# A change to a kernel

A Trainium2 kernel in raw Bass. Each change is traced through the code before it is run; then its result is given, and at the end why.

## The inputs

From the reference program:

~~~python
D_MODEL = 1024
BATCH = 1
SEQ = 1024
DEPTH = 2
DEC_BATCH = 8
DEC_SEQ = 4
PAST_LEN = 2048
PAGE_SIZE = 128
HEAD_DIM = 64
A_HEADS = 4
A_KV_HEADS = 2
IDX_HEADS = 4
IDX_DIM = 64
TOPK_MAX = 256
Q_BLOCK = 128
B_HEADS = 4
B_DK = 64
B_DV = 64
C_HEADS = 4
C_PATTERNS = ((128, 1), (512, 4), (2048, 16))
C_MAX_WINDOW = 2048
D_HEADS = 4
RET_DECAY_BASE = 5.0
ROPE_BASE = 10000.0
LIN_CHUNK = 64
N_BUCKETS = 32
MAX_DISTANCE = 2048
D_FF = -(-8 * D_MODEL // (3 * 256)) * 256
EPS = 1e-6
NEG_BIG = -1e30
F_FLOOR = 1e-30
D_IN = sum(w for _, w in IN_SPLITS)
MIX_WIDTH = (A_HEADS + C_HEADS + D_HEADS) * HEAD_DIM + B_HEADS * B_DV
kernel_name = 'hymba_style_dsa_hgrn2_dilated_retention_step'
F32 = jnp.float32
_drawn_inputs = setup_inputs
def setup_inputs(seed: int = 0) -> dict:
    key = jax.random.key(seed)
    ks = jax.random.split(key, 20)
    n_pages = PAST_LEN // PAGE_SIZE
    n_used = DEC_BATCH * n_pages
    n_pool = n_used + (n_used + 3) // 4
    c_buf = min(C_MAX_WINDOW, PAST_LEN)
    nrm = lambda k, shape, s: s * jax.random.normal(k, shape, F32)
    page_table = jax.random.permutation(ks[7], n_pool)[:n_used].reshape(DEC_BATCH, n_pages).astype(jnp.int32)
    return {
        'x_prompt': nrm(ks[0], (BATCH, SEQ, D_MODEL), 1.0),
        'x_sample': nrm(ks[1], (DEC_BATCH, DEC_SEQ, D_MODEL), 1.0),
        'cache_a_kv': nrm(ks[2], (DEPTH, n_pool, PAGE_SIZE, 2, A_KV_HEADS, HEAD_DIM), 1.0),
        'cache_a_kidx': nrm(ks[3], (DEPTH, n_pool, PAGE_SIZE, IDX_DIM), 1.0),
        'cache_c_kv': nrm(ks[4], (DEPTH, DEC_BATCH, c_buf, 2, C_HEADS, HEAD_DIM), 1.0),
        'state_hgrn': nrm(ks[5], (DEPTH, DEC_BATCH, B_HEADS, B_DK, B_DV), 1.0),
        'state_ret': nrm(ks[6], (DEPTH, DEC_BATCH, D_HEADS, HEAD_DIM, HEAD_DIM), 1.0),
        'page_table': page_table,
        'norm_mix': 1.0 + nrm(ks[8], (DEPTH, D_MODEL), 0.05),
        'w_in': nrm(ks[9], (DEPTH, D_MODEL, D_IN), D_MODEL ** -0.5),
        'hgrn_lb_logits': nrm(ks[10], (DEPTH, B_HEADS * B_DK), 1.0),
        'hgrn_norm': 1.0 + nrm(ks[11], (DEPTH, B_DV), 0.05),
        'rel_bias': nrm(ks[12], (N_BUCKETS, A_HEADS + C_HEADS), 0.1),
        'w_out': nrm(ks[13], (DEPTH, MIX_WIDTH, D_MODEL), MIX_WIDTH ** -0.5),
        'norm_ffn': 1.0 + nrm(ks[14], (DEPTH, D_MODEL), 0.05),
        'w_gate': nrm(ks[15], (DEPTH, D_MODEL, D_FF), D_MODEL ** -0.5),
        'w_up': nrm(ks[16], (DEPTH, D_MODEL, D_FF), D_MODEL ** -0.5),
        'w_down': nrm(ks[17], (DEPTH, D_FF, D_MODEL), D_FF ** -0.5),
        'norm_final': 1.0 + nrm(ks[18], (D_MODEL,), 0.05),
    }
def setup_inputs(seed=0):
    import zlib
    import numpy as np
    out = dict(_drawn_inputs(seed))
    spreads = {}
    factors = {'rel_bias': 4.374}
    for name, (base, spread) in spreads.items():
        noise = np.random.default_rng([zlib.crc32(name.encode()), seed]).standard_normal(out[name].shape)
        drawn = base * np.exp(spread * noise) if base else spread * noise
        out[name] = jnp.asarray(drawn.astype(out[name].dtype))
    for name, factor in factors.items():
        out[name] = (out[name] * factor).astype(out[name].dtype)
    return out
~~~

## The kernel

This version passes the check below. Parts that the changes do not touch are left out, as marked.

~~~python
from contextlib import ExitStack
import math
import numpy as np
import concourse.bass as bass
from concourse import mybir
F32 = mybir.dt.float32
F32R = mybir.dt.float32r
BF16 = mybir.dt.bfloat16
U32 = mybir.dt.uint32
I32 = mybir.dt.int32
ALU = mybir.AluOpType
ACT = mybir.ActivationFunctionType
AX = mybir.AxisListType.X
P = 128
D = 1024
DEPTH = 2
SEQ = 1024
NB, NT = 8, 4
NS = NB * NT
TT = SEQ + NS
KR = D // P
NCH, CW = 3, TT // 3
TILES = SEQ // P
PAST, PAGE, NPAGE, POOL = 2048, 128, 16, 160
E = 64
# ... lines 26 to 33 left out
CK = 896
CW_KEYS = CK + NS
SLOT = 8 * 132
NSLOT = 4
J_A, J_B, J_CV, J_C, J_D, J_OUT, J_GU = 0, 7, 15, 17, 21, 29, 37
# ... lines 39 to 46 left out
C_ONES, C_BD = _take(P), _take(P)
# ... lines 48 to 61 left out
XO, MIX, AQ, AV, BI, CR, CV, SC, SS, QZA, WORK = (
    0, 8448, 16896, 20064, 21252, 23556, 27780, 30084, 35332, 34308, 37412)
SQ, ACC, VAR = (33664, 8448), (35776, 10560), (33664, 11616)
BR, WKEY, IQ, RELU, IQZ, IOWN, FLAGS = 0, 6336, 8448, 11616, 13664, 14176, 11616
# ... lines 66 to 68 left out
KB = [WKEY, MIX, 14848]
SP, SPT = 10560, 12672
LOG = [10560, SC]
PTB = [14656, SC + 4096]
OSB = [QZA, SC + 6144]
BIAS = [[WKEY, SS], [0, 2048]]
# ... lines 75 to 85 stand in the diff
CPT = [SC + 6528 + j * P for j in range(6)] + [AQ - P, BI - 132]
COS, SIN_T, DEC = BI, BI + TT, SC + 6528
NDV, DOWN = 20992, 29504
STAGE = [10496, 34308, 34308 + 9 * P]
STAGED = [0, 0, 1, 2, 1, 2, 1, 2]
# ... lines 91 to 95 left out
HT = SIL + 3 * CW
INIT, LSUM, LDIL, LOWN = 14000, QZA, SC, SC + 4 * 384
SCO = [0, 384, 896, 1536, 2304, 3200]
def build(nc, xT, wjobs, gains, consts, bits_u, ropet, decays, onehot, linemask, relb, lblog, ptab,
# ... lines 100 to 102 left out
    with ctx:
        def sb(name, shape, dt=F32, stack=ctx):
            return stack.enter_context(nc.sbuf_tensor(name, shape, dt))
        with ExitStack() as once:
            Hn = sb("Hn", [P, KR, TT], F32, once)
            WS = sb("WS", [P, NSLOT, SLOT], F32, once)
            U = sb("U", [P, WORK], F32, once)
# ... lines 110 to 123 left out
        sm = sb("sm", [P, 160])
# ... lines 125 to 128 left out
        PS = ctx.enter_context(nc.psum_tensor("PS", [P, 8, 512], F32))
        PSF = PS[:, :, :].rearrange("p b n -> p (b n)")
        Hnf = Hn[:, :, :].rearrange("p r t -> p (r t)")
# ... lines 132 to 158 left out
        def sem(name):
            s = ctx.enter_context(nc.semaphore(name))
            layer_sems.append(s)
            return s
        nrm_sq, nrm_acc, nrm_sum, nrm_inv, nrm_done = map(
            sem, ("nrm_sq", "nrm_acc", "nrm_sum", "nrm_inv", "nrm_done"))
        pj_ps, pj_ev = sem("pj_ps"), sem("pj_ev")
        pd_ps, pd_ev, pd_in, pd_rot, pd_val, pd_gate = (
            sem(f"pd_{q}") for q in ("ps", "ev", "in", "rot", "val", "gate"))
        pd_st = [sem(f"pd_st{i}") for i in range(3)]
        out_dma, x_out, x_in = sem("out_dma"), sem("x_out"), sem("x_in")
        sc_ps, sc_relu, sc_acc = sem("sc_ps"), sem("sc_relu"), sem("sc_acc")
        iqz0, iqz = sem("iqz0"), sem("iqz")
        ik_in = [sem(f"ik_in{i}") for i in range(4)]
        ss_ps, ss_relu, ss_wsel, ss_sum, ss_done = map(sem, ("ss_ps", "ss_relu", "ss_wsel", "ss_sum", "ss_done"))
        bi_in = [sem("bi_in0"), sem("bi_in1")]
        at_qk, at_add, at_exp, at_rc, at_tr, at_pt, at_pv, at_rb, at_mix = map(
            sem, ("at_qk", "at_add", "at_exp", "at_rc", "at_tr", "at_pt", "at_pv", "at_rb", "at_mix"))
        qz0, qz = sem("qz0"), sem("qz")
        kp_in = [sem("kp_in0"), sem("kp_in1"), sem("kp_in2")]
        vp_in = [sem("vp_in0"), sem("vp_in1"), sem("vp_in2")]
        cb_in = [sem(f"cb_in{i}") for i in range(4)]
        as_l1 = sem("as_l1")
        as_k, as_qk, as_max, as_exp, as_dg, as_tr, as_pt, as_v, as_os, as_ot, as_mix = map(
# ... lines 183 to 189 stand in the diff
            sem, ("g_ready", "g_tr", "g_kn", "g_kv", "g_s", "g_in", "g_vb"))
        g_sin, g_skv, g_sst, g_o, g_sq, g_mean, g_cen, g_inv, g_gate, g_mix = map(
            sem, ("g_sin", "g_skv", "g_sst", "g_o", "g_sq", "g_mean", "g_cen", "g_inv", "g_gate", "g_mix"))
        gu_ps, gu_silu, gu_h = sem("gu_ps"), sem("gu_silu"), sem("gu_h")
        w_split, dn_ps, dn_add = sem("w_split"), sem("dn_ps"), sem("dn_add")
        sbias_in = sem("sbias_in")
        def cst(c, n):
            return CT[:, c:c + n]
        ident = cst(C_ID, P)
        def rows(base, n):
            return U[:, base:base + n * TT].rearrange("p (r t) -> p r t", t=TT)
        aq, iq, br, cr = rows(AQ, 3), rows(IQ, 3), rows(BR, 6), rows(CR, 4)
# ... lines 202 to 204 left out
        dr, zd, gate_d = Hn[:, 0:4, :], Hn[:, 4:8, :], Hn[:, 4:6, :]
        ndv = U[:, NDV:NDV + 2048].rearrange("p (i c) -> p i c", c=256)
        vown = (nbi[0:NS, 8, :], U[0:NS, DOWN:DOWN + 256])
        mixall = rows(MIX, KR)
        mixa, mixb, mixc, mixd = (mixall[:, 2 * m:2 * m + 2, :] for m in range(4))
        kld, qed = Hn[:, 0:2, :], Hn[:, 2:4, :]
        scs = [U[:, SC + SCO[i - 2]:SC + SCO[i - 2] + (i + 1) * P] for i in range(2, TILES)]
# ... lines 212 to 218 left out
        MX, RS, RC = sm[:, 140:144], sm[:, 144:148], sm[:, 148:152]
        WQ = sm[:, 8:44].rearrange("p (i h) -> p i h", h=4)
        WCOL = sm[:, 44:45]
        CNT, NEED, CGT = sm[:, 45:52], sm[:, 52:59], sm[:, 59:66]
        GMIX, GFFN, HG = sm[:, 66:74], sm[:, 74:82], sm[:, 82:83]
        LB, OML, EPSC = sm[:, 83:85], sm[:, 85:87], sm[:, 90:91]
        SMX, SRS, SRC = sm[:, 87:88], sm[:, 88:89], sm[:, 89:90]
        WSEL = sm[:, 96:128]
        THR, CAND, KEEP, SGN = smu[:, 0:7], smu[:, 7:14], smu[:, 14:21], smu[:, 21:28]
        THRF, CANDF = THR.bitcast(F32), CAND.bitcast(F32)
        NRM = ((nrm_sq, nrm_acc, nrm_sum, nrm_inv, 0), (nrm_sq, nrm_acc, nrm_sum, nrm_inv, 1),
# ... lines 230 to 311 left out
        def pages(eng, L, pool_ap, dst, done, n, part=0):
# ... lines 313 to 315 left out
            for p in range(NPAGE):
                o = dst + p * PAGE
                eng.dma_start(U[part:part + pool_ap.shape[1], o:o + PAGE],
                              pool_ap[bass.ds(places[p] + L * POOL, 1)].rearrange("a p n -> (a p) n")
                              ).then_inc(done, 16)
# ... lines 321 to 369 left out
        def _(sp):
# ... lines 371 to 374 left out
            with sp.Fori(0, DEPTH) as L:
# ... lines 376 to 379 left out
                def store(dst, src):
                    sp.dma_start(dst, src).then_inc(out_dma, 16)
# ... lines 382 to 429 left out
                def held(n):
                    return Hnf[:, HK[n % 4]:HK[n % 4] + 2 * CK]
# ... lines 432 to 435 left out
                sp.dma_start(U[64:80, DILB:DILB + CW_KEYS], bdil.rearrange("h t s -> (h t) s")).then_inc(sbias_in, 16)
# ... lines 437 to 444 left out
                sp.wait_ge(g_sst, 1)
# ... lines 446 to 450 left out
                sp.dma_start(U[:, COS:COS + TT], ropet[:, 0:TT]).then_inc(tab_in, 16)
                sp.dma_start(U[:, SIN_T:SIN_T + TT], ropet[:, TT:2 * TT]).then_inc(tab_in, 16)
                for o in range(0, P, 64):
                    for a, z in ((0, 32), (32, 0)):
# ... lines 455 to 461 stand in the diff
                sp.wait_ge(at_mix, 2 * NU)
                sp.dma_start(U[:, SIN:SIN + 1024], lay(sr)).then_inc(st_in, 16)
                sp.dma_start(U[0:NS, DOWN:DOWN + 256].rearrange("p (r c) -> p r c", r=2), dval[0:NS, :, 8 * P:9 * P]
                             ).then_inc(pd_val, 16)
# ... lines 466 to 468 left out
                for r in range(2):
                    sp.dma_start(ndv[:, :, r * P:(r + 1) * P],
                                 dval[:, r, 0:8 * P].rearrange("p (i c) -> p i c", c=P)).then_inc(pd_val, 16)
                sp.wait_ge(as_mix, 2)
# ... lines 473 to 478 stand in the diff
                store(lay(rtS), U[:, SIN:SIN + 1024])
                sp.wait_ge(out_dma, 176)
                sp.wait_ge(layer_done, 4 * (L + 1))
                sp.sem_inc(scrap, 1)
# ... lines 483 to 485 left out
            sp.dma_start(yT, Hn[:, :, :]).then_inc(out_dma, 16)
            sp.wait_ge(out_dma, 16)
        @block.tensor
        def _(pe):
# ... lines 490 to 495 left out
            def norm_sums(which):
                _, acc, done, _, base = NRM[which]
                o = ACC[NRM_AT[which]]
                for c in range(NCH):
                    pe.wait_ge(acc, 9 * base + 6 + c + 1)
                    mm(PS[:, (6 + c) % 8, 0:CW], cst(C_ONES, P), U[:, o + c * CW:o + (c + 1) * CW],
                       start=True, stop=True).then_inc(done, 1)
            def project(L, nos):
                for n in nos:
# ... lines 505 to 510 left out
                    if kind == "T":
                        for c in range(NCH):
                            for k in range(KR):
                                if n == 0 and k % 4 == 0:
                                    pe.wait_ge(nrm_done, 2 * c + k // 4 + 1)
                                i = mm(PS[:, base + c, 0:CW], w[:, k, :], Hn[:, k, c * CW:(c + 1) * CW],
                                       start=k == 0, stop=k == KR - 1)
                    else:
                        for t in range(9):
                            m = P if t < 8 else NS
                            for k in range(KR):
                                i = mm(PS[0:m, base + t // 3, (t % 3) * nc_:(t % 3 + 1) * nc_],
                                       Hn[:, k, t * P:t * P + m], w[:, k, :], start=k == 0, stop=k == KR - 1)
# ... lines 524 to 643 left out
            def sample_a(L):
# ... lines 645 to 716 left out
                pe.wait_ge(as_os, 1)
# ... lines 718 to 754 left out
            def c_values(seqs, bank):
                for n in seqs:
                    mm(PS[lane(n), bank, 0:256], U[0:NS, CPT[7]:CPT[7] + P][:, lane(n)], ncv[0:NS, 8, :],
                       start=True, stop=False, skip_group_check=True)
                for n in seqs:
                    pe.wait_ge(cb_in[n % 4], 16 * (n // 4 + 3))
                for j in range(7):
                    for n in seqs:
                        o = j * 256
                        v = U[:, VC[n - 4] + o:VC[n - 4] + o + 256] if n >= 4 else Hnf[:, HK[n] + o:HK[n] + o + 256]
                        m = mm(PS[lane(n), bank, 0:256], U[:, CPT[j]:CPT[j] + P][:, lane(n)], v,
                               start=False, stop=j == 6, skip_group_check=True)
                        if j == 6:
                            m.then_inc(as_v, 1)
            def c_mix():
                pe.wait_ge(as_os, 3)
# ... lines 771 to 774 left out
            def gla(k, steps):
# ... lines 776 to 838 left out
                else:
                    pe.wait_ge(g_dec, 1)
# ... lines 841 to 866 left out
                if k == 1:
                    pe.wait_ge(g_dec, 2)
# ... lines 869 to 882 left out
                m.then_inc(g_in, 1)
                pe.wait_ge(g_kn, 3 * k + 3)
                pe.wait_ge(g_vb, k + 1)
                for h in range(H):
                    a, r = (h % 2) * 64, h // 2
# ... lines 888 to 899 stand in the diff
                for k in range(n):
                    if ready is not None and k % 4 == 0:
                        pe.wait_ge(nrm_done, ready + k // 4 + 1)
                    wh, wl = w(k)
                    xh, xl = x(k)
# ... lines 905 to 912 left out
            def project_out(L):
                pe.wait_ge(g_inv, 2)
                for m in range(KR):
                    pe.wait_ge(wo_split, m + 1)
                    hi, lo = out_hi(m), WSR[:, (J_OUT + m) % NSLOT, 0:1024]
                    for c in range(NCH):
# ... lines 919 to 921 left out
                        t = slice(c * CW, (c + 1) * CW)
                        for k in range(KR):
# ... lines 924 to 926 left out
                            mm(PS[:, u % 6, 0:CW], hi[:, w], mix_hi(k)[:, t], start=k == 0, stop=False)
                            mm(PS[:, u % 6, 0:CW], hi[:, w], HNHR[:, k, t], start=False, stop=False)
                            i = mm(PS[:, u % 6, 0:CW], lo[:, w], mix_hi(k)[:, t], start=False, stop=k == KR - 1)
                        i.then_inc(wo_ps, 1)
            def ffn_part(f, n):
                for r in range(n):
                    jg, ju = J_GU + 2 * r, J_GU + 2 * r + 1
                    for c in range(NCH):
# ... lines 935 to 938 left out
                        def x(k):
                            return HNHR[:, k, c * CW:(c + 1) * CW], HnR[:, k, c * CW:(c + 1) * CW]
                        for b, j in enumerate((jg, ju)):
                            if c == 0:
                                pe.wait_ge(w_split, f * PJ + 2 * r + b + 1)
                            i = split_products(PS[:, 2 * (t % 3) + b, 0:CW], halves(j), x, KR,
# ... lines 945 to 947 left out
                for m in range(KR):
# ... lines 949 to 952 left out
                    for c in range(NCH):
                        def x(k):
                            o = k * TT + c * CW
                            return HDHR[:, o:o + CW], HDLR[:, o:o + CW]
                        split_products(PS[:, 3 * (m % 2) + c, 0:CW], halves(j), x, n).then_inc(dn_ps, 1)
            norm_sums(2)
            with pe.Fori(0, DEPTH) as L:
# ... lines 960 to 969 left out
                    a = (h // 2) * 64
                    return aq[a:a + 64, 2, o:o + w]
                sample_a(L)
                pe.wait_ge(as_mix, 1)
# ... lines 974 to 989 stand in the diff
                c_values(range(4, NB), 4)
                gla(1, STEPS_D)
                head_mean(1, mixd, (g_o, 2), g_mean, 2)
                head_mean(1, Hn[:, 0:2, :], (g_sq, 2), g_mean, 3)
                project_out(L)
                norm_sums(0)
# ... lines 996 to 1003 left out
        def _(act):
            def copy(out, in_):
                return act.activation(out, in_, ACT.Copy)
# ... lines 1007 to 1011 left out
            def norm_squares(which, ready):
                sq, acc, _, _, base = NRM[which]
                at, tot = SQ[NRM_AT[which]], ACC[NRM_AT[which]]
                for m in range(KR):
                    if m < KR - 1:
                        ready(3 * m + 3)
# ... lines 1018 to 1020 left out
                        act.activation(U[:, o:o + TT], X[:, m, :], ACT.Square).then_inc(sq, 1)
                        continue
                    act.wait_ge(acc, 9 * base + m - 2)
                    for c in range(NCH):
                        ready(3 * m + c + 1)
                        o = at + (m % 2) * TT + c * CW
                        act.activation(U[:, o:o + CW], X[:, m, c * CW:(c + 1) * CW], ACT.Square).then_inc(sq, 1)
            def norm_inverse(which):
                _, _, done, inv, base = NRM[which]
                o = VAR[NRM_AT[which]]
                for c in range(NCH):
                    act.wait_ge(done, NCH * base + c + 1)
                    act.activation(U[:, o + c * CW:o + (c + 1) * CW], PS[:, (6 + c) % 8, 0:CW], ACT.Ln, bias=EPSC,
                                   scale=1.0 / D)
                act.drain()
                for c in range(NCH):
                    v = U[:, o + c * CW:o + (c + 1) * CW]
                    act.activation(v, v, ACT.Exp, scale=-0.5).then_inc(inv, 1)
            norm_squares(2, lambda n: act.wait_ge(x_ld[(n - 1) // 3 // 2], 16))
            act.wait_ge(lb_step, 1)
            act.activation(sm[:, 132:136], sm[:, 132:136], ACT.Exp).then_inc(lb_step, 1)
# ... lines 1042 to 1049 left out
            act.dma_start(bdil[:, :, CK:CW_KEYS], own[4:8]).then_inc(line_tab, 16)
# ... lines 1051 to 1056 left out
            def project(nos):
                for n in nos:
# ... lines 1059 to 1061 left out
                    scale = E ** -0.5 if j in (J_A + 4, J_A + 5, J_C, J_C + 1) else 1.0
# ... lines 1063 to 1066 left out
                    else:
# ... lines 1068 to 1071 left out
                        copy(dst[0:NS, 8, :], PS[0:NS, base + 2, 2 * nc_:3 * nc_]).then_inc(pj_ev, 1)
# ... lines 1073 to 1106 left out
            def spread_q(k):
                act.wait_ge(qz0, k + 1)
                for h in range(H):
                    if k == 0:
                        a, at, src = (h // 2) * 64, QZA, aq[:, h % 2, :]
                    else:
                        a, at, src = (h % 2) * 64, QZC[h // 2], cr[:, h // 2, :]
# ... lines 1114 to 1116 left out
            def attend(k):
                for s in range(NU + 2):
                    if k == 0 and s == NU // 2:
                        act.wait_ge(as_k, NB + 4)
                        copy(HLOG, PSF[:, 0:CW_KEYS]).then_inc(as_l1, 1)
# ... lines 1122 to 1130 left out
                    if s >= 2:
# ... lines 1132 to 1136 left out
                        copy(U[:, o:o + P], PS[:, 7, 0:P]).then_inc(at_rb, 1)
            def retain(i, chunks=range(NCH)):
                at = STAGE[STAGED[i]]
                for c in chunks:
# ... lines 1141 to 1143 left out
                    if i < 6:
                        copy(U[:, at + c * CW:at + (c + 1) * CW], PS[:, 5 + c, 0:CW]).then_inc(pd_ev, 1)
                    elif c < 2:
                        copy(U[:, at + c * 384:at + (c + 1) * 384], PS[:, 5 + c, 0:384]).then_inc(pd_ev, 1)
                    else:
                        copy(U[:, at + 768:at + 1024], PS[:, 7, 0:256])
                        copy(U[0:NS, at + 1024:at + 1152], PS[0:NS, 7, 256:384]).then_inc(pd_ev, 1)
# ... lines 1151 to 1158 left out
            def sample_a():
# ... lines 1160 to 1164 left out
                act.activation(U[:, SP:SP + SW], PSF[:, 0:SW] , ACT.Exp, bias=SMX, scale=E ** -0.5,
                               accum_out=SRS).then_inc(as_exp, 1)
                retain(2, (0,))
                for b in range(5):
# ... lines 1169 to 1171 left out
                    if b == 4:
                        copy(U[0:NS, SPT + 2048:SPT + 2176], PS[0:NS, 0, 0:P]).then_inc(as_pt, 1)
                    else:
                        copy(U[:, SPT + b * 512:SPT + (b + 1) * 512], PS[:, (0, 2, 3, 4)[b], :]).then_inc(as_pt, 1)
# ... lines 1176 to 1180 left out
                copy(U[:, SP:SP + 256], PS[:, 1, 0:256]).then_inc(as_os, 1)
                retain(7, (0,))
                act.wait_ge(as_ot, 1)
                for h in range(H):
                    r = h // 2
                    i = copy(tokens(mixa[:, h % 2, :])[r * 64:r * 64 + 64],
# ... lines 1187 to 1189 left out
            def c_exp():
                act.wait_ge(as_max, 2)
                act.activation(HLOG, HLOG, ACT.Exp, bias=SMX, scale=-E ** -0.5, accum_out=SRS).then_inc(as_exp, 1)
            def c_turn():
                act.wait_ge(as_tr, 6)
                copy(U[:, CPT[0]:CPT[0] + 512], PS[:, 4, :]).then_inc(as_pt, 1)
                act.wait_ge(as_tr, 7)
                copy(U[:, CPT[4]:CPT[4] + 256], PS[:, 5, 0:256])
                copy(U[:, CPT[6]:CPT[6] + P], PS[:, 5, 256:384])
# ... lines 1199 to 1205 stand in the diff
                    r, a = h // 2, (h % 2) * 64
                    o = r * P + NT * h
                    i = copy(tokens(mixc[:, r, :])[a:a + 64], pairs(PS[a:a + 64, 5, o:o + 1], 272))
                i.then_inc(as_mix, 1)
            def evict_b():
                att = att_units(0)
                for s in range(NB_DVE, len(STEPS_B)):
# ... lines 1213 to 1219 left out
                    for b in range(n):
                        p = 2 * w * b
                        i = copy(dst[p:p + w, :, p + w:p + 2 * w], prod[p:p + w, :, b, :])
                    i.then_inc(g_msa, 1)
            def states(k):
                for r in range(2):
                    act.wait_ge(g_tr, 3 * k + r + 1)
                    copy(U[:, KT + r * 1024:KT + (r + 1) * 1024], PSF[:, 3072:4096]).then_inc(g_kn, 1)
                act.wait_ge(g_tr, 3 * k + 3)
                copy(U[0:NS, KTS:KTS + 256], PS[0:NS, 7, 0:256]).then_inc(g_kn, 1)
                mix = (mixb, mixd)[k]
                act.wait_ge(g_sin, k + 1)
                for r in range(2):
                    copy(mix[:, r, SEQ:TT], PS[:, 6, r * NS:(r + 1) * NS])
                act.wait_ge(g_in, k + 1)
# ... lines 1235 to 1253 stand in the diff
                act.drain()
                act.activation(z1, z1, ACT.Exp, scale=-0.5).then_inc(g_inv, 1)
            def gates(f, n):
                for t in range(3 * n):
                    act.wait_ge(gu_ps, f * (3 * PART) + t + 1)
                    act.activation(U[:, SIL + (t % 3) * CW:SIL + (t % 3 + 1) * CW], PS[:, 2 * (t % 3), 0:CW],
                                   ACT.Silu).then_inc(gu_silu, 1)
            with act.Fori(0, DEPTH) as L:
# ... lines 1262 to 1272 left out
                act.activation(br[:, 0:2, :], br[:, 0:2, :], ACT.Silu).then_inc(g_act, 1)
                act.activation(br[:, 2:4, :], br[:, 2:4, :], ACT.Sigmoid).then_inc(g_act, 1)
                sample_a()
                spread_q(1)
                act.wait_ge(pd_st[1], 64)
                attend(0)
                act.drain()
                c_exp()
# ... lines 1281 to 1297 stand in the diff
                norm_inverse(0)
                with act.Fori(0, NPART) as f:
                    gates(f, PART)
                gates(NPART, LASTR)
                act.wait_ge(gu_ps, 3 * PART * NPART + 3 * LASTR)
# ... lines 1303 to 1308 left out
        def _(v):
            tt, ts, stt = v.tensor_tensor, v.tensor_scalar, v.scalar_tensor_tensor
            def gather(which, m):
                sq, acc, _, _, base = NRM[which]
                at, tot = SQ[NRM_AT[which]], ACC[NRM_AT[which]]
                if m < KR - 1:
                    v.wait_ge(sq, 10 * base + m + 1)
                    o = at + (m % 2) * TT
                    tt(out=U[:, tot:tot + TT], in0=U[:, tot:tot + TT], in1=U[:, o:o + TT], op=ALU.add).then_inc(acc, 1)
                    return
                v.drain()
                for c in range(NCH):
                    v.wait_ge(sq, 10 * base + m + c + 1)
                    o = at + (m % 2) * TT + c * CW
                    t = U[:, tot + c * CW:tot + (c + 1) * CW]
                    tt(out=t, in0=t, in1=U[:, o:o + CW], op=ALU.add).then_inc(acc, 1)
            v.memset(EPSC, EPS)
            v.wait_ge(init_in, 7 * 16)
            v.tensor_copy(idb[:, :], ident)
            for q in range(5):
                v.wait_ge(line_ps, q + 1)
                tt(out=U[0:8, LSUM + q * 436:LSUM + (q + 1) * 436], in0=PS[0:8, q, 0:436],
# ... lines 1331 to 1341 left out
            lbm, lbd, lbs = sm[:, 128:130], sm[:, 132:136].rearrange("p (r l) -> p r l", r=2), sm[:, 136:138]
            tt(out=lbm, in0=LBL[:, :, 0], in1=LBL[:, :, 1], op=ALU.max)
            v.drain()
            tt(out=lbd, in0=LBL[:, :, :], in1=bc(lbm, 2, DEPTH), op=ALU.subtract).then_inc(lb_step, 1)
            v.wait_ge(lb_step, 2)
            tt(out=lbs, in0=lbd[:, :, 0], in1=lbd[:, :, 1], op=ALU.add)
# ... lines 1348 to 1350 left out
            tt(out=lbd, in0=lbd, in1=bc(lbs, 2, DEPTH), op=ALU.mult)
            v.drain()
            tt(out=lbm, in0=lbd[:, :, 0], in1=lbd[:, :, 1], op=ALU.add)
            tt(out=LBS[:, 0, :], in0=lbd[:, :, 0], in1=lbd[:, :, 0], op=ALU.subtract)
# ... lines 1355 to 1361 left out
            def norm_apply(at, gain, split, ready=None):
                for c in range(NCH):
                    if ready:
                        v.wait_ge(*ready(c))
# ... lines 1366 to 1375 left out
            def score():
# ... lines 1377 to 1387 left out
                ts(WSEL, cst(C_TOK, NS), WCOL, None, ALU.mult).then_inc(ss_wsel, 1)
                u = 0
                for h in range(H):
                    for i in range(2, TILES):
# ... lines 1392 to 1395 left out
                        if h == 0:
                            ts(scs[i - 2], r, w, None, ALU.mult).then_inc(sc_acc, 1)
# ... lines 1398 to 1475 left out
            def attend(k):
                if k == 1:
                    v.wait_ge(out_dma, 144)
                for s in range(NU + 2):
# ... lines 1480 to 1509 left out
                    if s >= 2:
# ... lines 1511 to 1514 left out
                        tt(out=(mixa, mixc)[k][:, p, i * P:(i + 1) * P], in0=PS[:, 6, 0:P], in1=U[:, o:o + P],
                           op=ALU.mult).then_inc(at_mix, 1)
# ... lines 1517 to 1525 left out
            def sample_a():
# ... lines 1527 to 1529 left out
                ts(SMX, SMX, -E ** -0.5, None, ALU.mult).then_inc(as_max, 1)
                v.wait_ge(as_exp, 1)
                norm_rows()
            def norm_rows():
                v.reciprocal(SRC, SRS)
                v.drain()
                ts(DG(0), ident, SRC, None, ALU.mult).then_inc(as_dg, 1)
            def c_max():
# ... lines 1538 to 1541 left out
                ts(SMX, SMX, E ** -0.5, None, ALU.mult).then_inc(as_max, 1)
# ... lines 1543 to 1548 left out
            def split_mix(k):
                halve(mix_hi(k), HNHR[:, k, :], mixall[:, k, :]).then_inc(mx_split, 1)
            def add_out(L):
                v.wait_ge(x_in, 32)
                for m in range(KR):
                    if 2 <= m < 6:
                        split_out(L, m + 2)
                    for c in range(NCH):
# ... lines 1557 to 1559 left out
                        tt(out=xx, in0=PS[:, u % 6, 0:CW], in1=xx, op=ALU.add).then_inc(wo_add, 1)
# ... lines 1561 to 1568 left out
            def states(k):
# ... lines 1570 to 1603 left out
                i.then_inc(g_sst, 1)
            def decay_b():
                v.wait_ge(g_act, 2)
# ... lines 1607 to 1610 left out
            def gla_b():
# ... lines 1612 to 1616 left out
                def diagonal(s, r, half):
                    v.wait_ge(g_att, s + 1)
                    tt(out=att[:, r, :, 4 * half:4 * half + 4, :],
                       in0=PSF[:, 1024 * (s % 3):1024 * (s % 3 + 1)].rearrange("p (a c t) -> p a c t", a=2, c=4),
                       in1=bc(bc(cst(C_ID, P), 1, 4), 1, 2), op=ALU.mult).then_inc(g_msk, 1)
# ... lines 1622 to 1628 left out
                def update(l, r):
# ... lines 1630 to 1632 left out
                    tt(out=qs[:, :, 1, :], in0=qs[:, :, 1, :], in1=bc(b[:, 0::2], 2, w), op=ALU.mult)
                    tt(out=ks[:, :, 0, :], in0=ks[:, :, 0, :], in1=bc(b[:, 1::2], 2, w), op=ALU.mult
# ... lines 1635 to 1651 left out
                ts(kg, f0, -1.0, 1.0, ALU.mult, ALU.add).then_inc(g_ready, 1)
                v.memset(U[0:NS, ATS:ATS + P], 0.0)
                tt(out=qf, in0=q, in1=f0, op=ALU.mult).then_inc(g_qf, 1)
                v.wait_ge(as_exp, 2)
                norm_rows()
                for l in range(1, 8):
                    b = blk[l - 1][:, :, 0:2 * TW[l]]
                    tt(out=blk[l], in0=b[:, :, 0::2], in1=b[:, :, 1::2], op=ALU.mult)
                    v.drain()
                for s, (l, r, half) in enumerate(STEPS_B):
                    if l == 0:
                        diagonal(s, r, half)
                        continue
                    if r == 0:
                        v.drain()
                    v.wait_ge(g_att, s + 1)
                    update(l, r)
                    if s < NB_DVE:
# ... lines 1670 to 1685 stand in the diff
                if part == 0:
                    stt(out=dr[:, r, :], in0=dr[:, r, :], scalar=f, in1=cos, op0=ALU.mult, op1=ALU.mult)
                elif part == 1:
                    stt(out=zd[:, r, :], in0=zd[:, r, :], scalar=f, in1=sin, op0=ALU.mult, op1=ALU.mult)
                else:
                    i = tt(out=zd[:, r, :], in0=zd[:, r, :], in1=dr[:, r, :], op=ALU.add)
                    if r == 3:
                        i.then_inc(g_ready, 1)
            def decay_d():
                v.drain()
                for dst, zr, c0, c1 in ((kld, 2, C_KD, C_KDS), (qed, 0, C_QD, C_QDS)):
                    for r in range(2):
                        for lo, w, n, c in ((0, P, TILES, c0), (SEQ, NT, NB, c1)):
                            i = tt(out=dst[:, r, lo:lo + n * w].rearrange("p (c w) -> p c w", w=w),
                                   in0=zd[:, zr + r, lo:lo + n * w].rearrange("p (c w) -> p c w", w=w),
                                   in1=bc(CT[:, c + r * w:c + (r + 1) * w], 1, n), op=ALU.mult)
                    i.then_inc(g_dec, 1)
            def gla_d():
# ... lines 1704 to 1706 left out
                for s, (_, r, half) in enumerate(STEPS_D):
                    v.wait_ge(g_att, len(STEPS_B) + s + 1)
                    tt(out=att[:, r, :, 4 * half:4 * half + 4, :],
                       in0=PSF[:, 1024 * (s % 3):1024 * (s % 3 + 1)].rearrange("p (a c t) -> p a c t", a=2, c=4),
                       in1=bc(dec[:, r], 2, 4), op=ALU.mult).then_inc(g_msk, 1)
                for a in range(2):
                    i = tt(out=ats[:, a::2, :], in0=PS[0:NS, 6 + a, 0:2 * NS].rearrange("p (r t) -> p r t", r=2),
                           in1=U[0:NS, DEC + H * P:DEC + DECAYS].rearrange("p (h t) -> p h t", h=H)[:, a::2, :],
                           op=ALU.mult)
                i.then_inc(g_sat, 1)
            def finish_d(L):
                z1 = Hn[:, 2:4, :]
                v.wait_ge(g_in, 2)
                for k in range(4, 6):
                    split_mix(k)
                v.wait_ge(g_mean, 2)
                for r in range(2):
                    m3 = mixd[:, r, :].rearrange("p (c w) -> p c w", w=CW)
                    i = stt(out=m3, in0=PS[:, 3 * r:3 * r + 3, 0:CW], scalar=-1.0, in1=m3, op0=ALU.mult, op1=ALU.add)
                i.then_inc(g_cen, 1)
                for m in range(4):
                    split_out(L, m)
                v.wait_ge(g_inv, 2)
                tt(out=mixd, in0=mixd, in1=z1, op=ALU.mult)
                v.drain()
                v.wait_ge(g_gate, 2)
                tt(out=mixd, in0=mixd, in1=gate_d, op=ALU.mult).then_inc(g_mix, 1)
                v.drain()
                for k in range(6, 8):
                    split_mix(k)
# ... lines 1737 to 1741 left out
            def ffn_part(L, f, n):
                for r in range(n):
# ... lines 1744 to 1746 left out
                    for c in range(NCH):
                        t = 3 * r + c
                        v.wait_ge(gu_silu, f * (3 * PART) + t + 1)
                        hi = HDHR[:, t * CW:(t + 1) * CW]
                        lo = HDLR[:, t * CW:(t + 1) * CW]
                        x = U[:, HT + (t % 3) * CW:HT + (t % 3 + 1) * CW]
                        tt(out=x, in0=PS[:, 2 * (t % 3) + 1, 0:CW], in1=U[:, SIL + (t % 3) * CW:SIL + (t % 3 + 1) * CW],
                           op=ALU.mult)
# ... lines 1755 to 1758 left out
                for m in range(KR):
                    for c in range(NCH):
                        v.wait_ge(dn_ps, f * (3 * KR) + 3 * m + c + 1)
                        xx = X[:, m, c * CW:(c + 1) * CW]
                        tt(out=xx, in0=PS[:, 3 * (m % 2) + c, 0:CW], in1=xx, op=ALU.add).then_inc(dn_add, 1)
# ... lines 1764 to 1773 left out
            with v.Fori(0, DEPTH) as L:
# ... lines 1775 to 1778 left out
                v.tensor_copy(HG, GN[:, bass.ds(L + (2 * DEPTH + 1) * KR, 1)])
                v.tensor_copy(LB, LBS[:, bass.ds(L, 1), :].rearrange("p a r -> p (a r)"))
                v.drain()
                ts(OML, LB, -1.0, 1.0, ALU.mult, ALU.add)
                score()
                select()
                decay_b()
# ... lines 1786 to 1796 stand in the diff
                add_out(L)
                v.drain().then_inc(gu_h, 3)
                v.drain().then_inc(dn_add, 3 * KR)
                norm_apply(0, GFFN, True, lambda c: (nrm_inv, c + 1))
                for i in (2, 3):
# ... lines 1802 to 1816 left out
def _constants():
# ... lines 1818 to 1821 left out
    ct[:, C_BD:C_BD + P] = (p[:, None] // E == p[None] // E) / E
# ... lines 1823 to 1829 left out
    ts, tt = tok[:, None], tok[None]
    same = ts // NT == tt // NT
    decays = np.zeros((P, DECAYS), f)
    for h in range(H):
        decays[:, h * P:(h + 1) * P] = np.where(t >= s, np.exp(np.maximum(t - s, 0) * lg[h]), 0)
        decays[0:NS, H * P + h * NS:H * P + (h + 1) * NS] = np.where(
            same & (tt >= ts), np.exp(np.maximum(tt - ts, 0) * lg[h]), 0)
# ... lines 1837 to 1848 left out
    rows = 8 * ((ht // NT == head[None]) & (ht % NT == p[None] % NT))
    ct[32:48, C_REP:C_REP + P] = rows
    ct[64:80, C_REP:C_REP + P] = rows
# ... lines 1852 to 1954 left out
    sp = lambda a: a.reshape(DEPTH, 2, E, 2, E).transpose(0, 3, 1, 2, 4).reshape(DEPTH, 1, H, E, E)
# ... lines 1956 to 1960 left out
~~~

## The check

Each version is built for the chip and then run in the instruction-level simulator with its race detector on. The run must end, and the outputs must be finite and agree with the reference within bounds. A version can fail by a data race, a semaphore race, a deadlock, NaN or inf, wrong values, a read of memory that it has not written, or a refusal by the build. The simulator fills memory that was never written with NaN and refuses most reads of bytes that still belong to an earlier tile.

## Change 1, to the kernel above

~~~diff
--- before.py
+++ after.py
@@ -75,11 +75,11 @@
 PAIRS = [((0, 2), (1, 3)), ((0, 1), (2, 3))]
 FIRST, TIES = FLAGS + 2100, WORK - 1536
 QF, KG, TB, ATT_B, ATT_D = AQ, AQ + 2 * TT, WKEY, 12672, AQ
-ZB = AQ
+ZB, ZI = AQ, WKEY
 TW = [0, 528, 264, 128, 64, 32, 16, 8]
 KT = SC
 ST, SIN, VB, KTS, ATS = KT + 2048, KT + 3072, KT + 4096, KT + 6144, KT + 6400
-DILB, QZC, OSC = SC + 2816, [SC + 1280, SC + 1984], [WKEY, WKEY + 256]
+DILB, QZC, OSC = SC + 2816, [SC + 1280, SC + 1984], [AQ + 4 * CK, AQ + 4 * CK + 256]
 HK = [0, 2 * CK, 4 * CK, 6 * CK]
 HL = 8 * CK
 VC = [MIX + 6 * TT, 4 * TT, AQ, AQ + 2 * CK]
@@ -183,7 +183,7 @@
             sem, ("as_k", "as_qk", "as_max", "as_exp", "as_dg", "as_tr", "as_pt", "as_v", "as_os", "as_ot", "as_mix"))
         wo_ps, wo_add, wo_split, mx_split = map(sem, ("wo_ps", "wo_add", "wo_split", "mx_split"))
         tab_in, dec_in, st_in = sem("tab_in"), sem("dec_in"), sem("st_in")
-        g_act, g_dec = sem("g_act"), sem("g_dec")
+        g_act, g_dec, g_gated = sem("g_act"), sem("g_dec"), sem("g_gated")
         g_qf, g_z, g_att, g_msk, g_msa, g_sat = map(
             sem, ("g_qf", "g_z", "g_att", "g_msk", "g_msa", "g_sat"))
         g_ready, g_tr, g_kn, g_kv, g_s, g_in, g_vb = map(
@@ -455,7 +455,8 @@
                         sp.dma_start(zd[o + z:o + z + 32], dtok[o + a:o + a + 32, 0:4, :]).then_inc(pd_rot, 16)
                 bias_tiles(1, 1)
                 cached(cv, 4, U[:, VC[0]:VC[0] + 2 * CK])
-                sp.wait_ge(g_mix, 1)
+                sp.wait_ge(g_gated, 1)
+                sp.wait_ge(g_mean, 1)
                 for n in range(5, NB):
                     cached(cv, n, U[:, VC[n - 4]:VC[n - 4] + 2 * CK])
                 sp.wait_ge(out_dma, 144)
@@ -473,6 +474,7 @@
                 sp.dma_start(X[:, 0:4, :], xres[:, 0:4, :]).then_inc(x_in, 16)
                 sp.wait_ge(g_sat, 2)
                 sp.dma_start(gate_d, dtok[:, 4:6, :]).then_inc(pd_gate, 16)
+                sp.wait_ge(g_mix, 1)
                 sp.dma_start(X[:, 4:8, :], xres[:, 4:8, :]).then_inc(x_in, 16)
                 sp.wait_ge(g_sst, 2)
                 store(lay(rtP), U[:, ST + 7 * P:ST + 8 * P])
@@ -888,12 +890,15 @@
                     m = mm(PS[a:a + 64, 4 + r, :], U[0:NS, KTS + r * P + a:KTS + r * P + a + 64],
                            U[0:NS, VB + h * 512:VB + (h + 1) * 512], start=True, stop=True, skip_group_check=True)
                 m.then_inc(g_skv, 1)
-            def head_mean(k, src, ready, done, times):
+            def head_mean(k, src, ready, done, times, banks=((0, 1, 2), (3, 4, 5))):
                 pe.wait_ge(*ready)
-                pe.wait_ge(g_sst, k + 1)
+                if k == 1:
+                    pe.wait_ge(g_sst, 2)
                 for r in range(2):
+                    if k == 0 and r == 1:
+                        pe.wait_ge(g_sst, 1)
                     for c in range(NCH):
-                        m = mm(PS[:, 3 * r + c, 0:CW], cst(C_BD, P), src[:, r, c * CW:(c + 1) * CW],
+                        m = mm(PS[:, banks[r][c], 0:CW], cst(C_BD, P), src[:, r, c * CW:(c + 1) * CW],
                                start=True, stop=True)
                 m.then_inc(done, 1)
             def split_products(out, w, x, n, ready=None):
@@ -974,16 +979,14 @@
                 attend(0, qa, ka, lambda h, j: na[:, j, (h // 2) * 64:(h // 2) * 64 + 64])
                 pe.wait_ge(at_mix, NU)
                 gla(0, STEPS_B)
-                c_values(range(4), 7)
-                head_mean(0, rows(ZB, 2), (g_sq, 1), g_mean, 1)
-                pe.wait_ge(g_inv, 1)
+                c_values(range(4), 0)
+                head_mean(0, rows(ZB, 2), (g_sq, 1), g_mean, 1, ((1, 3, 7), (4, 5, 6)))
                 def qc(h, o, w):
                     a = (h % 2) * 64
                     return cr[a:a + 64, h // 2, o:o + w]
                 def kc(h, o, w):
                     a = (h % 2) * 64
                     return cr[a:a + 64, 2 + h // 2, o:o + w]
-                pe.wait_ge(g_mix, 1)
                 pe.wait_ge(as_os, 2)
                 attend(1, qc, kc, lambda h, j: ncv[:, j, h * 64:(h + 1) * 64])
                 pe.wait_ge(at_mix, 2 * NU)
@@ -1199,7 +1202,7 @@
                 copy(U[0:NS, CPT[7]:CPT[7] + P], PS[0:NS, 5, 384:512]).then_inc(as_pt, 1)
             def c_out(half):
                 act.wait_ge(as_v, NB + 4 * half + 4)
-                copy(U[:, OSC[half]:OSC[half] + 256], PS[:, (7, 4)[half], 0:256]).then_inc(as_os, 1)
+                copy(U[:, OSC[half]:OSC[half] + 256], PS[:, (0, 4)[half], 0:256]).then_inc(as_os, 1)
             def c_mix():
                 act.wait_ge(as_ot, 2)
                 for h in range(H):
@@ -1235,19 +1238,29 @@
                 for r in range(2):
                     i = copy(mix[:, r, 0:SEQ], PSF[:, 1024 * r:1024 * (r + 1)])
                 i.then_inc(g_o, 1)
-            def finish(k):
-                z0, z1 = (rows(ZB, 2), rows(ZB + 2112, 2)) if k == 0 else (Hn[:, 0:2, :], Hn[:, 2:4, :])
-                gate = (br[:, 4:6, :], gate_d)[k]
-                if k == 0:
-                    act.drain()
-                    act.activation(z0, mixb, ACT.Square).then_inc(g_sq, 1)
-                else:
-                    act.wait_ge(g_cen, 1)
-                    act.activation(z0, mixd, ACT.Square).then_inc(g_sq, 1)
-                if k == 1:
-                    act.wait_ge(pd_gate, 16)
-                act.activation(gate, gate, ACT.Silu).then_inc(g_gate, 1)
-                act.wait_ge(g_mean, (1, 3)[k])
+            def norm_b():
+                z1 = rows(ZI, 2)
+                act.drain()
+                act.activation(rows(ZB, 2), mixb, ACT.Square).then_inc(g_sq, 1)
+                act.activation(br[:, 4:6, :], br[:, 4:6, :], ACT.Silu).then_inc(g_gate, 1)
+                c_out(0)
+                act.activation(sm[:, 159:160], EPSC, ACT.Exp)
+                act.wait_ge(g_mean, 1)
+                copy(z1[:, 0, 0:2 * CW].rearrange("p (c w) -> p c w", w=CW), PS[:, 1:4:2, 0:CW])
+                copy(z1[:, 0, 2 * CW:TT], PS[:, 7, 0:CW])
+                copy(z1[:, 1, :].rearrange("p (c w) -> p c w", w=CW), PS[:, 4:7, 0:CW])
+            def inverse_b():
+                z1 = rows(ZI, 2)
+                act.activation(z1, z1, ACT.Ln, bias=EPSC)
+                act.drain()
+                act.activation(z1, z1, ACT.Exp, scale=-0.5).then_inc(g_inv, 1)
+            def finish_d():
+                z0, z1 = Hn[:, 0:2, :], Hn[:, 2:4, :]
+                act.wait_ge(g_cen, 1)
+                act.activation(z0, mixd, ACT.Square).then_inc(g_sq, 1)
+                act.wait_ge(pd_gate, 16)
+                act.activation(gate_d, gate_d, ACT.Silu).then_inc(g_gate, 1)
+                act.wait_ge(g_mean, 3)
                 for r in range(2):
                     act.activation(z1[:, r, :].rearrange("p (c w) -> p c w", w=CW), PS[:, 3 * r:3 * r + 3, 0:CW],
                                    ACT.Ln, bias=EPSC)
@@ -1281,17 +1294,17 @@
                 c_turn()
                 evict_b()
                 states(0)
-                finish(0)
-                c_out(0)
-                act.wait_ge(g_mix, 1)
+                norm_b()
                 attend(1)
                 c_out(1)
                 c_mix()
+                act.drain()
+                inverse_b()
                 act.wait_ge(out_dma, 144)
                 act.drain()
                 act.wait_ge(g_ready, 2)
                 states(1)
-                finish(1)
+                finish_d()
                 act.wait_ge(g_mix, 2)
                 act.wait_ge(out_dma, 176)
                 norm_squares(0, lambda n: act.wait_ge(wo_add, n))
@@ -1670,16 +1683,14 @@
                         level(s, l, r)
                     if l == 2 and r == 1:
                         sample_levels()
+            def gate_b():
+                v.wait_ge(g_sq, 1)
+                v.wait_ge(g_gate, 1)
+                stt(out=mixb, in0=mixb, scalar=HG, in1=br[:, 4:6, :], op0=ALU.mult, op1=ALU.mult).then_inc(g_gated, 1)
             def finish_b():
-                z1 = rows(ZB + 2112, 2)
-                v.wait_ge(g_mean, 1)
-                ts(mixb, mixb, HG, None, ALU.mult)
-                v.drain()
                 v.wait_ge(g_inv, 1)
-                tt(out=mixb, in0=mixb, in1=z1, op=ALU.mult)
-                v.drain()
-                v.wait_ge(g_gate, 1)
-                tt(out=mixb, in0=mixb, in1=br[:, 4:6, :], op=ALU.mult).then_inc(g_mix, 1)
+                tt(out=mixb, in0=mixb, in1=rows(ZI, 2), op=ALU.mult).then_inc(g_mix, 1)
+                v.drain()
             def rope(part, r):
                 cos, sin = U[:, COS:COS + TT], U[:, SIN_T:SIN_T + TT]
                 f = 1.0 if r < 2 else E ** -0.5
@@ -1786,11 +1797,14 @@
                 attend(0)
                 gla_b()
                 states(0)
-                finish_b()
+                gate_b()
                 attend(1)
                 decay_d()
                 gla_d()
-                for k in range(4):
+                for k in range(2):
+                    split_mix(k)
+                finish_b()
+                for k in range(2, 4):
                     split_mix(k)
                 states(1)
                 finish_d(L)
~~~

### Trace

1. The hunks, in order.
 - Constants: adds `ZI = WKEY`; moves `OSC` from `[WKEY, WKEY+256]` to `[AQ+4*CK, AQ+4*CK+256]`.
 - Semaphores: adds `g_gated`.
 - SP: the wait `g_mix>=1` before the `cached(cv, n…)` loads becomes `g_gated>=1` plus `g_mean>=1`. A wait `g_mix>=1` moves ahead of the `X[:, 4:8]` load.
 - PE: `head_mean` takes banks, and waits on `g_sst` only before r=1 for k=0. `c_values(range(4))` goes to bank 0. The waits on `g_inv` and `g_mix` before `attend(1)` go.
 - ACT: `c_out(0)` reads bank 0. `finish` splits into `norm_b`, `inverse_b` and `finish_d`; `sm[:,159:160]` is written.
 - DVE: `finish_b` splits into `gate_b` before `attend(1)` and `finish_b` after `gla_d`.

2. Addresses. TT=1056, CK=896. WKEY=6336, so ZI spans 6336..8448, and MIX starts at 8448. BR spans 0..6336. AQ=16896, so ZB spans 16896..19008. AQ+4*CK=20480, so OSC is 20480..20992, ending exactly at NDV=20992. VC=[8448+6336=14784, 4224, 16896, 18688], each 1792 long: 14784..16576, 4224..6016, 16896..18688, 18688..20480. OSC begins where the last VC ends. AV=20064, BI=21252.

3. Is OSC free when `c_out(0)` writes it? AV occupies 20064..21252 in the A phase, KG=AQ+2112=19008..21120, and the old z1 was 19008..21120. QF and KG belong to the B recurrence; KG is read by PE transposes and products. `c_out(0)` follows `states(0)` and `norm_b`'s Square on ACT. `states(0)` waits `g_tr` and `g_in`, and the old ACT wrote the same words (z1) only later, after `g_mean`. The PE part of KG (transposes and chunk products) completes before `g_in`; DVE's reads of KG for levels precede those. `c_out(0)` itself waits `as_v>=NB+4`, set by matmuls after all of gla(0). That orders it behind PE. ACT's waits on `g_in` order DVE's part.

4. Who reads OSC later? PE `c_mix` waits `as_os>=3`; its operand lies in omitted lines and presumably uses OSC. Between, ndv (20992 on) does not touch 20480..20992. CPT[6]=AQ-128=16768, CPT[7]=BI-132=21120..21248. No overlap. ATT_D=AQ: `gla_d` writes att from 16896, 2 rows*2*8*128=4096 wide, so to 20992, which covers OSC. In the PE program `c_mix` presumably precedes gla(1); printed are `attend(1)`, `at_mix 2*NU`, then c_values second half and gla. DVE `gla_d` follows `decay_d`, and writes att after `g_att >= len(STEPS_B)+s+1`, which PE sets in gla(1). VC[2], VC[3] also lie under ATT_D, read by `c_values(4..)`, which precedes gla(1) on PE. Does c_mix precede gla(1)? The hunk prints `pe.wait_ge(at_mix, 2 * NU)` then `c_values(range(4, NB), 4)` then `gla(1, STEPS_D)`, with one hidden gap: the after numbering of 975 to 989 covers the hunk, whose last line is the `at_mix` wait, and the next printed line is `c_values`, directly followed by `gla`. So `c_mix` is not between these. Line 771-774 of `c_mix` and 776-838 of `gla` are omitted; `gla` may call `c_mix` for k=1. Such a call must precede or interleave.

5. Test of that. ACT runs `attend(1)`, `c_out(1)`, `c_mix`, and only then `states(1)`. ACT `c_mix` waits `as_ot>=2`, reading PS bank 5. gla(1) steps use PSF 1024*(s%3), which covers banks 0..5. So PE's `c_mix` transposes into bank 5 occur within gla(1), after `as_os>=3`. Are they before or after DVE's att write over 20480..20992? The highest att words: att[:,1, 1, 4:8] in a [P,2,2,8,128] form: r=1 starts at 18944, a=1 at 19968, chunks 4..7 at 20480..20992. That is exactly half=1, a=1, r=1, the last step of STEPS_D. If PE's `c_mix` comes before the last product step that sets `g_att`, the order holds. With STEPS_D of four steps (r, half), step s=2 uses banks 4,5, and the fourth step banks 0,1. `c_mix` using bank 5 must sit either before s=2 or after its mask. Placement just after the first two steps would order it. The choice of the last eighth of ATT_D fits a deliberate one. The deciding lines are left out; the printed text does not contradict it.

6. PSUM for `c_values(range(4), 0)`. Previously bank 7, with `states` g_sin in bank 6 and outputs in PSF 0..2048 (banks 0-3). Now bank 0 is written while ACT copies banks 0,1 (r=0) and 2,3 (r=1) of gla output to mixb. PE must wait for those reads. `c_values` has no wait on `g_o`. Its waits are `cb_in` only, and its first matmul, with `ncv[0:NS,8,:]`, waits on nothing printed. ACT `states(0)`: waits `g_in>=1`, then copies PSF 0:1024 and 1024:2048, `i.then_inc(g_o,1)`. PE: `m.then_inc(g_in,1)`, then `wait g_kn 3k+3`, `g_vb k+1`, then sample KV in banks 4,5 with `g_skv`, then gla ends. ACT's g_kn third increment occurs before the `g_in` wait, so it does not order the bank 0 copy. After `g_skv`, does gla wait more? Between line 888 and the end of gla, only the hunk line `m.then_inc(g_skv,1)` and then `def head_mean` are printed contiguously. So PE runs straight from `g_skv` to `c_values` into bank 0.

7. Does `g_vb>=1` or anything in lines 882-888 order it? `g_vb` is DVE's or ACT's copy of V values; its setter is left out. In `states` for DVE lines are left out. `g_vb` may be incremented after something, but nothing printed ties it to `g_o`. ACT increments `g_kn` before the bank copies. Could DVE wait for `g_o` before `g_vb`? DVE `states` waits `g_skv` and others; VB=KT+4096 is a U buffer built from sample values, with no reason to follow g_o. An indirect order by `cb_in` could cover at most the j loop, after the first four matmuls have already written bank 0. PE's first write, start=True on lanes n of bank 0, follows `g_in` by the four sample-KV matmuls, while ACT's copy of PSF[:,0:1024] takes about 172/1.2+1024/1.2, near 1 us. The Trainium skill states a TensorE write and a ScalarE read of one bank and quadrant at once are a collision.

8. Does mixb also get the wrong contents? Possibly, but the unordered access to bank 0 comes first. One alternative is line 866-882 with `g_in` issued after... the final `m.then_inc(g_in,1)` is the signal ACT waits on before the reads, so reads lie after it by construction, and PE's remaining waits are `g_kn 3` (set before) and `g_vb 1`. Only an unseen `g_vb` behind `g_o` would close it.

9. `head_mean(0)`: waits `g_sq>=1`, which ACT sets after the `g_o` copies and a drain, so banks 1 and 3 are safe; bank 7's KT use ended at g_kn 3, and bank 6's copy by ACT precedes g_sq. Banks 4,5 wait `g_sst>=1`. These close.

10. `attend(1)` after head_mean: PE waits `as_os>=2`, set before ACT's copies of head-mean banks 1,3,7,4,5,6. Removed waits on `g_inv` formerly covered the reads. ACT increments `as_os` in `c_out(0)`, then waits `g_mean`, then copies. PE passes `as_os 2` and starts the first QK product in its banks without ordering against those copies unless `attend` itself holds: its early waits are left out. Bank 6 serves PV and bank 7 the product with `RC` later, after ACT's exp, which ACT issues after the copies. QK banks are hidden; banks 0 and 2 are left free by the choice (1,3,7 and 4,5,6), which suggests QK uses 0 and 2 first, closing via ACT order.

11. Other places. `gate_b` waits `g_sq` before overwriting mixb, and PE's mean reads ZB, closed. SP loads over VC[1] (gate 4224..) wait `g_gated`, over ZB wait `g_mean`, closed. ZI at WKEY overlaps BIAS[0][0], so `bias_tiles(1,1)` into WKEY or 0 depends on BIAS[1]=[0,2048], whose reach stays below 6336; closed. `inverse_b` has a drain before it. X[:,4:8] waits g_mix.

12. Forecast: the riskiest access is `c_values(range(4), 0)` writing bank 0 with no printed wait on `g_o`, against ACT's copy of PSF[:,0:1024]; a data race on PSUM is the likely first failure. An unseen wait behind `g_vb` is the remaining route to a pass.

Verdict before the run: it fails with a data race (chance of passing: 40 in 100).

### Result

The version failed with a data race.

~~~text
PsumBankConflict: PSUM bank conflict (core 0): Activation READ(PS) and the earlier PE WRITE(PS) both use PSUM bank 0, partitions 0-31, and nothing orders them: the earlier instruction is PE instruction #2192 and engine Activation is only synchronized with PE instructions through #2187.
Prior Instruction I-9959 :  PE Matmult out=[dt.float32@PS_set:[[4096, 32], [1, 256]]] in=[dt.float32@U_set+29828:[[37412, 32], [1, 256]], dt.float32@U_set+21120:[[37412, 32], [1, 32]]] start_tensor_calc=True stop_tensor_calc=False tile_size=(32, 32) tile_position=(0, 0) 
Current Instruction I-14284 : ACT Activation wait:S[g_in]>=1 out=[dt.float32@U_set+10560:[[37412, 128], [1, 1024]]] in=[dt.float32@PS_set:[[4096, 128], [1, 1024]], 0, 1, 0] func=ActivationFunctionType.Copy 
~~~

## Trying a fix

Step 6 found it: PE #2192 reads CPT[7] at 21120 and opens `c_values(range(4), 0)`, while ACT's copy into mixb at 10560, ordered only through #2187, reads bank 0. PE must wait for `g_o`, which follows both output copies, before writing bank 0.

~~~diff
--- before.py
+++ after.py
@@ -980,4 +980,5 @@
                 pe.wait_ge(at_mix, NU)
                 gla(0, STEPS_B)
+                pe.wait_ge(g_o, 1)
                 c_values(range(4), 0)
                 head_mean(0, rows(ZB, 2), (g_sq, 1), g_mean, 1, ((1, 3, 7), (4, 5, 6)))
~~~

ACT raises `g_o` after both copies of banks 0 to 3, so the wait orders all of `c_values` behind them. Those copies need only semaphores that PE has already raised, so no cycle arises, and the count is 1 in each layer. The remaining risk is `attend(1)`: its QK banks are left out, and `as_os` 2 precedes ACT's copies of the mean banks. Banks 0 and 2 stay free, which likely suffices. Chance of passing: 77 in 100.

The patched version passed the check.

The run confirms that waiting for `g_o` orders the bank 0 reuse; no chip was used. The patch cures the fault and keeps the change's banks, but `c_values` can no longer overlap either output copy, though only the r=0 copy reads bank 0. The forecast's "the count is 1 in each layer" fits only the awaited value: `states(1)` raises `g_o` to 2. Its view of the QK banks was a guess at left-out lines.

## Why change 1 failed

The rule is on the PSUM page of the Trainium skill: two engines on one bank and quadrant at once collide. Before the change bank 7 protected these lines: the two output copies do not read it, and Activation's last read of it before `c_out(0)` is the copy that raises `g_kn` to 3, for which the tensor engine waits. A chip would be exposed too: the page measured wrong data and error 1004.

The trace in hindsight. The forecast was right. Step 6 decided it and step 7 tested the one hidden escape, `g_vb`; the message settles that `g_vb` orders nothing here.

Step 4 is false in "the after numbering of 975 to 989" and in "one hidden gap": those are line numbers of the version before the change, and no line is hidden between the `at_mix` wait and `c_values`; its conclusion stands. Step 10 is right that the removed wait on `g_inv` formerly covered the reads; the removed `g_mix` wait, which stood there as well, covered them too. Step 11 says "BIAS[1]=[0,2048], whose reach stays below 6336", which rests on unseen tile widths.

Steps 4 and 5 place `c_mix` inside gla(1) from left-out lines, and step 5's claim about the last step of `STEPS_D` rests on an order that is not printed. Step 10's doubt about the banks that `attend(1)` takes first is not settled by the first message. The patched version still lets Activation copy banks 1, 3, 4, 5, 6 and 7 after it raises `as_os` to 2, with the tensor engine's wait for that count before `attend(1)`; the checker found no race there.

To carry over. When a product moves to another PSUM bank, list the last reads and writes of that bank by other engines and find the wait on the writer's engine that follows them; a semaphore that merely releases those accesses does not order them before the new write.
